# A change to a kernel

A Trainium2 kernel in raw Bass. Each change is traced through the code before it is run; then its result is given, and at the end why.

## The inputs

From the reference program:

~~~python
D_MODEL = 1024
BATCH = 1
SEQ = 256
DEPTH = 1
N_META = 16
S5_GROUP = 16
S5_GROUPS = 32
S5_WIDTH = S5_GROUP * S5_GROUPS
S5_STATE = 64
DT_MIN = 0.001
DT_MAX = 0.1
HG_HEADS = 4
HG_HEAD_DIM = 128
HG_WIDTH = HG_HEADS * HG_HEAD_DIM
CHUNK = 64
N_BRANCH = 2
IN_WIDTH = S5_WIDTH + 4 * HG_WIDTH + N_BRANCH * D_MODEL
IN_SPLITS = (S5_WIDTH, S5_WIDTH + HG_WIDTH, S5_WIDTH + 2 * HG_WIDTH,
             S5_WIDTH + 3 * HG_WIDTH, S5_WIDTH + 4 * HG_WIDTH)
N_EXPERTS = 32
TOP_K = 4
D_EXPERT = D_MODEL
SWIGLU_ALPHA = 1.702
SWIGLU_LIMIT = 7.0
MOE_BLOCK = 256
EPS = 1e-6
kernel_name = "hybrid_s5_hgrn2_moe_meta"
~~~

The reference program's inputs, by name, type and shape:

~~~text
x: float32 [1, 256, 1024]
meta_tokens: float32 [16, 1024]
norm1_gain: float32 [1, 1024]
w_in: float32 [1, 1024, 4608]
s5_lambda_re: float32 [1, 32, 64]
s5_lambda_im: float32 [1, 32, 64]
s5_log_dt: float32 [1, 32]
s5_b_re: float32 [1, 32, 64, 16]
s5_b_im: float32 [1, 32, 64, 16]
s5_c_re: float32 [1, 32, 16, 64]
s5_c_im: float32 [1, 32, 16, 64]
s5_d: float32 [1, 32, 16]
s5_w_glu: float32 [1, 512, 512]
hgrn_lb_logits: float32 [2, 512]
hgrn_norm_gain: float32 [1, 512]
w_branch_s5: float32 [1, 512, 1024]
w_branch_hgrn: float32 [1, 512, 1024]
w_out: float32 [1, 1024, 1024]
norm2_gain: float32 [1, 1024]
w_router: float32 [1, 1024, 32]
b_router: float32 [1, 32]
w_gate_up: float32 [1, 32, 1024, 2048]
b_gate_up: float32 [1, 32, 2048]
w_down: float32 [1, 32, 1024, 1024]
b_down: float32 [1, 32, 1024]
final_norm_gain: float32 [1024]
~~~

## The kernel

This version passes the check below. Parts that the changes do not touch are left out, as marked.

~~~python
from contextlib import ExitStack
import numpy as np
import concourse.bass as bass
from concourse import mybir
F32 = mybir.dt.float32
I32 = mybir.dt.int32
U32 = mybir.dt.uint32
ALU = mybir.AluOpType
ACT = mybir.ActivationFunctionType
AX = mybir.AxisListType.X
P = 128
META, SEQ = 16, 256
TOK = META + SEQ
D = 1024
KD = D // P
W5 = 512
KW = W5 // P
HEADS = 4
STATES = 32 * 64
ST = STATES // P
TT = SEQ // P
E = 32
TOPK = 4
SLOTS = 64
EXTRA = 16
ITEMS = E + EXTRA
UP, DOWN = 4, 2
PIECES = UP + DOWN
PC = 4096
PLACES = 8
ROUND = 4
HOME = [2, 4, 5, 7, 3, 6, 0, 1]
EPS = 1e-6
LIMIT = 7.0
LEVELS = [64, 32, 16, 8, 4, 2, 1]
MAGIC = 1.5 * 2.0 ** 23
TWO_PI = 6.2831850
GELU_C = 2 * 0.7978845608028654
C_ID, C_TRI, C_MASK = 0, P, 2 * P
C_T = C_MASK + len(LEVELS) * 64
C_IE = C_T + TOK
C_IS = C_IE + E
C_GC = C_IS + SLOTS
C_GB = C_GC + 2
C_PI = C_GB + 2
C_SEL = C_PI + 1
C_ALL = C_SEL + META
# ... lines 48 to 66 left out
def build(nc, a, out):
    with ExitStack() as ctx:
        def sb(name, shape, dt=F32):
            return ctx.enter_context(nc.sbuf_tensor(name, shape, dt))
        def sem(name):
            return ctx.enter_context(nc.semaphore(name))
        ring = sb("ring", [P, PLACES, PC])
        cst = sb("cst", [P, C_ALL])
        x = sb("x", [P, TT, D])
        gates = sb("gates", [P, 2 * KD, SEQ])
        w_mix = sb("w_mix", [P, 10240])
        ones = sb("ones", [P, P])
# ... lines 79 to 88 left out
        def at(t, lo, *dims):
            n = int(np.prod(dims))
            v = t[:, lo:lo + n]
            if len(dims) == 1:
                return v
            names = "abcd"[:len(dims)]
            return v.rearrange("p (%s) -> p %s" % (" ".join(names), " ".join(names)),
                               **{k: d for k, d in zip(names, dims)})
# ... lines 97 to 107 left out
        v_a = at(ringf, L1, TT, W5)
        ogT = at(ringf, L1 + 1024, KW, SEQ)
        blk = at(ringf, L1 + 2048, 4, 4, P)
        win = [at(ringf, s * 4096, KD, 512) for s in range(2)]
        qT = at(ringf, 2 * PC, KW, SEQ)
        kT = at(ringf, 2 * PC + 1024, KW, TOK)
        bT = at(ringf, 2 * PC + 2112, KW, TOK)
# ... lines 115 to 119 left out
        NT = TOK
# ... lines 121 to 142 left out
        M0 = B0
        y5 = at(ringf, M0, KW, SEQ)
        yt = at(ringf, M0 + 1024, KW, SEQ)
        g5 = at(ringf, M0 + 2048, KW, SEQ)
        fT = at(ringf, M0 + 3072, KW, TOK)
        sg = at(ringf, M0 + 4160, KW, SEQ)
        bc = at(ringf, M0 + 5184, 1024)
        kc = at(ringf, M0 + 6208, 1024)
# ... lines 151 to 162 left out
        o2 = at(w_mix, 0, 1024)
        yh = at(w_mix, 0, KW, SEQ)
        orn = at(w_mix, 1024, 1024)
        w_out = at(ringf, 0, KD, D)
        mrg = at(ringf, L0, KD, SEQ)
        w_glu = at(w_mix, 0, KW, W5)
        w_b5 = at(w_mix, 2048, KW, D)
        w_bh = at(w_mix, 6144, KW, D)
        x2 = at(w_mix, 0, TT, D)
        sumT = at(w_mix, 2048, KD, SEQ)
        xgT = at(w_mix, 4096, 2, 2, 2, SLOTS)
        xgS = at(w_mix, 8576, 512)
# ... lines 175 to 179 left out
        ysl = at(w_mix, 6656, 512)
        ctr = at(w_mix, 7168, SEQ)
        pick = at(w_mix, 7424, TT, SLOTS)
        pickw = at(w_mix, 7552, TT, 2, SLOTS)
        ohb = w_mix[0:2 * E, 7808:7808 + SLOTS]
        wrt = at(w_mix, 9472, KD, E)
# ... lines 186 to 190 left out
        ps = [ctx.enter_context(nc.psum_tensor(f"ps{i}", [P, 512], F32)) for i in range(8)]
# ... lines 192 to 203 left out
        half = rout[0:1, 626:628]
        slT = rout[0:E, 640:640 + SEQ]
        wtT = rout[0:E, 896:896 + SEQ]
        islot = at(rout, 1152, TT, ITEMS + 2)
        iwt = at(rout, 1256, TT, ITEMS + 2)
        slot, wt = ([table[:, t, 0:E] for t in range(TT)] for table in (islot, iwt))
        s = {}
        for n in """consts xload0 xload1 meta rows s5rows bload cload glu_w branch5_w branchh_w out_w expert_rows
# ... lines 212 to 223 left out
                    pick_ready gathered xg_ready gate_in gate_sg h_done
                    ct_mm ct_ready ysl_ready comb0 comb1 added0 added1 piece_used w_last xgs_ready xg_turned
                    grow_in down_bias last_sum
                    acol dch ach w_gate w_up ohb_ready h_turned hT_ready w_pickw var_in root_out""".split():
# ... lines 228 to 233 left out
        GROUPS = [0, 2, 1, 3, 4, 5, 6, 7, 8]
        NG = len(GROUPS)
        V_GROUP = 3
        SUM_PARTS = (NG, 0)
        PROJ = [(n, m) for n in range(NG) for m in range(3 if GROUPS[n] == V_GROUP else 4)]
        PROJ.insert(PROJ.index((V_GROUP + 1, 1)), SUM_PARTS)
        def load_piece(q, e, r):
            i, place = r % PIECES, r % PLACES
            src = gu_d[:, bass.ds(e * UP + i, 1), :] if i < UP else dn_d[:, bass.ds(e * DOWN + (i - UP), 1), :]
            q.dma_start(ring[:, HOME[place]:HOME[place] + 1, :], src).then_inc(landed[place], 16)
# ... lines 244 to 293 left out
            def load_round(q, last):
                e = None
                for r in range(PLACES, ROUND * PIECES + (0 if last else PLACES)):
                    if e is None or r % PIECES == 0:
                        e = sp.value_load(idx[0:1, bass.ds(q * ROUND + r // PIECES, 1)], min_val=0, max_val=E - 1)
                    sp.wait_ge(s["piece_used"], q * (ROUND * PIECES) + (r - PLACES + 1))
                    load_piece(sp, e, r)
            with sp.Fori(0, more_rounds) as q:
                load_round(q, False)
            load_round(more_rounds, True)
            for t in range(TT):
                sp.wait_ge(s["w_last"], t + 1)
                sp.dma_start(out.rearrange("b (t p) d -> p (b t) d", p=P)[:, t, :], x2[:, t, :]).then_inc(s["out_stored"], 16)
            sp.wait_ge(s["out_stored"], 16 * TT)
        @block.gpsimd
        def _(pool):
            nc.gpsimd.memset(ones[:, :], 1.0).then_inc(s["ones_set"], 1)
            z = slice(META, TOK)
            for i in range(ST):
                pool.wait_ge(s["scanned"], i + 1)
                if i >= 1:
                    pool.wait_ge(s["xim5"], i)
                if i >= 2:
                    pool.wait_ge(s["ysum"], i - 1)
                nc.gpsimd.tensor_tensor(out=pool_rot[0][:, z], in0=zre[:, z], in1=sinT[i % 2][:, z], op=ALU.mult)
                nc.gpsimd.tensor_tensor(out=pool_rot[1][:, z], in0=zim[:, z], in1=cosT[i % 2][:, z], op=ALU.mult)\
                    .then_inc(s["pool_turned"], 1)
                pool.wait_ge(s["pool_turned"], i + 1)
                nc.gpsimd.tensor_tensor(out=xim[i % 2][:, z], in0=pool_rot[0][:, z], in1=pool_rot[1][:, z], op=ALU.add)\
                    .then_inc(s["xim5"], 1)
        @block.scalar
        def _(act):
            n_ach = [0]
            def link(ins):
                n_ach[0] += 1
                ins.then_inc(s["ach"], 1)
                act.wait_ge(s["ach"], n_ach[0])
            def f(o, i, fn, **k):
                return nc.scalar.activation(o, i, fn, **k)
            act.dma_start(cst[:, :], a["shape_consts"]).then_inc(s["consts"], 16)
            act.dma_start(s5r[:, 0, :], a["s5_lambda_re"].rearrange("l (i g) p -> (l i) (g p)", g=2)).then_inc(s["s5rows"], 16)
            act.dma_start(s5r[:, 1, :], a["s5_lambda_im"].rearrange("l (i g) p -> (l i) (g p)", g=2)).then_inc(s["s5rows"], 16)
            act.dma_start(small[0:ST, 0:2], a["s5_log_dt"].rearrange("l (i g) -> (l i) g", g=2)).then_inc(s["s5rows"], 16)
            act.dma_start(bre, a["s5_b_re"].rearrange("l (i g) p h -> (g p) (l i) h", g=2)).then_inc(s["bload"], 16)
            act.dma_start(bim, a["s5_b_im"].rearrange("l (i g) p h -> (g p) (l i) h", g=2)).then_inc(s["bload"], 16)
            act.dma_start(cn[:, 0], a["s5_c_re"].rearrange("l (t g) h p -> (g h) (l t) p", t=4)).then_inc(s["cload"], 16)
            act.dma_start(cn[:, 1], a["s5_c_im"].rearrange("l (t g) h p -> (g h) (l t) p", t=4)).then_inc(s["cload"], 16)
            def root(n, v):
                act.wait_ge(s["var_in"], n)
                f(v, v, ACT.Sqrt).then_inc(s["root_out"], 1)
            for t in range(TT):
                root(1 + t, small[:, 4 + t:5 + t])
            root(3, small[0:META, 8:9])
            act.wait_ge(s["s5rows"], 48)
            f(small[0:ST, 2:4], small[0:ST, 0:2], ACT.Exp).then_inc(s["s5r_exp"], 1)
            act.wait_ge(s["s5r_v"], 1)
            f(s5r[:, 4, :], s5r[:, 2, :], ACT.Exp).then_inc(s["s5r_exp"], 1)
            act.wait_ge(s["s5r_ang"], 1)
            f(s5r[:, 6, :], s5r[:, 5, :], ACT.Sin, scale=TWO_PI).then_inc(s["s5r_sin"], 1)
            f(s5r[:, 7, :], s5r[:, 5, :], ACT.Sin, scale=TWO_PI / 2).then_inc(s["s5r_sin"], 1)
            def turns_of(i):
                if i >= 1:
                    act.wait_ge(s["rounded"], i)
                f(turns, steps, ACT.Identity, scale=s5c[:, 1, i:i + 1]).then_inc(s["ph"], 1)
            def sines_of(i):
                act.wait_ge(s["rounded"], i + 1)
                if i >= 2:
                    act.wait_ge(s["xs5"], i - 1)
                    act.wait_ge(s["xim5"], i - 1)
                f(sinT[i % 2], frac[i % 2], ACT.Sin, scale=-TWO_PI)
                if i >= 1:
                    act.wait_ge(s["sines"], i)
                link(f(absf, frac[i % 2], ACT.Abs))
                f(cosT[i % 2], absf, ACT.Sin, scale=-TWO_PI, bias=zero_c[:, 1:2]).then_inc(s["sines"], 1)
            n_proj = [0]
            def proj_copy(dst, rows=P):
                n = n_proj[0]
                n_proj[0] += 1
                act.wait_ge(s["proj"], n + 1)
                f(dst, ps[n % 2][0:rows, 0:dst.free_size()], ACT.Copy).then_inc(s["proj_free"], 1)
            for m in range(3):
                proj_copy(uT[:, m, :])
            act.wait_ge(s["s5cols_ready"], 1)
            act.wait_ge(s["consts"], 16)
            turns_of(0)
            turns_of(1)
            sines_of(0)
            proj_copy(uT[:, 3, :])
            dsts = [kT[:, m, :] for m in range(4)] + [qT[:, m, :] for m in range(4)]
            dsts += [v_a[:, 0, :], v_a[:, 1, :], v_parts] + [ogT[:, 0, :], (v_m[:, :], META)]
            dsts += [ogT[:, m, :] for m in range(1, 4)]
            dsts += [gates[:, m, :] for m in range(16)]
            def next_proj():
                d = dsts.pop(0)
                proj_copy(*d) if isinstance(d, tuple) else proj_copy(d)
            for i in range(ST):
                if i + 1 < ST:
                    sines_of(i + 1)
                if i + 2 < ST:
                    turns_of(i + 2)
                next_proj()
            act.wait_ge(s["gelu_in"], 1)
            f(yt, yt, ACT.Sigmoid, scale=GELU_C).then_inc(s["gelu_sig"], 1)
            act.wait_ge(s["acol"], 1)
            f(small[:, 20:24], small[:, 16:20], ACT.Sigmoid, scale=-1.0).then_inc(s["acol"], 1)
            f(fT, kT, ACT.Sigmoid).then_inc(s["f_sig"], 1)
            f(sg, qT, ACT.Sigmoid).then_inc(s["q_sig"], 1)
            next_proj()
            next_proj()
            act.wait_ge(s["kq_ready"], 1)
            act.wait_ge(s["glu_mm"], 1)
            for b in range(2):
                last = f(sg[:, 2 * b:2 * b + 2, :], ps[6 + b][:, :].rearrange("p (a n) -> p a n", a=2), ACT.Sigmoid)
            last.then_inc(s["glu_sig"], 1)
            act.wait_ge(s["g5_ready"], 1)
            f(yt, ogT[:, :, :], ACT.Sigmoid).then_inc(s["og_sig"], 1)
            act.wait_ge(s["f_ready"], 1)
            f(bT, fT, ACT.Ln).then_inc(s["logf"], 1)
            next_proj()
            next_proj()
            act.wait_ge(s["kh_in"], 1)
            f(kh, kh, ACT.Exp).then_inc(s["kh_exp"], 1)
            act.wait_ge(s["eb_in"], 1)
            f(eb, bc, ACT.Exp).then_inc(s["eb_out"], 1)
            for n in range(len(LEVELS)):
                act.wait_ge(s["decay_in"], n + 1)
                f(dec, dec, ACT.Exp).then_inc(s["decay_out"], 1)
                next_proj()
            while dsts:
                next_proj()
            act.wait_ge(s["proj_free"], len(PROJ))
            def gate_sigmoids(b):
                f(gates[:, 4 * b:4 * b + 4, :], gates[:, 4 * b:4 * b + 4, :], ACT.Sigmoid).then_inc(s["gate_sig"], 1)
            gate_sigmoids(0)
            gate_sigmoids(1)
            act.wait_ge(s["o_mm"], 1)
            for b in range(2):
                f(o2[:, 512 * b:512 * b + 512], ps[4 + b][:, :], ACT.Square).then_inc(s["o2_ready"], 1)
            act.wait_ge(s["ms_mm"], 1)
            f(rms[:, 0:8], ps[7][:, 0:8], ACT.Sqrt, scale=1.0 / P, bias=zero_c[:, 2:3]).then_inc(s["rms_out"], 1)
            gate_sigmoids(2)
            gate_sigmoids(3)
            for t in range(TT):
                for b in range(2):
                    act.wait_ge(s["sum_turned"], 2 * t + b + 1)
                    f(sumT[:, 4 * b:4 * b + 4, t * P:(t + 1) * P], ps[4 + 2 * t + b][:, :].rearrange("p (a n) -> p a n", a=4),
                      ACT.Copy).then_inc(s["sumT_ready"], 1)
                root(4 + t, small[:, 32 + t:33 + t])
                act.wait_ge(s["inv_ready"], t + 1)
                f(x2[:, t, :], x[:, t, :], ACT.Identity, scale=small[:, 34 + t:35 + t]).then_inc(s["x2_ready"], 1)
            act.wait_ge(s["logits_in"], TT)
            for t in range(TT):
                f(ex[t], lg[t], ACT.Exp, bias=nmx[t]).then_inc(s["exped"], 1)
            nc.scalar.preload_act_table(ACT.Sigmoid)
            def lay_gathered(w, bank):
                act.wait_ge(s["gathered"], w + 1)
                f(xgS, ps[bank][:, :], ACT.Copy).then_inc(s["xgs_ready"], 1)
            lay_gathered(0, 3)
            act.wait_ge(s["count_ready"], 1)
            n_items = act.value_load(idx[0:1, ITEMS:ITEMS + 1], min_val=E, max_val=ITEMS)
            def combine_parts(w):
                act.wait_ge(s["ct_mm"], w + 1)
                f(ctr, ps[5][:, 0:SEQ], ACT.Copy).then_inc(s["ct_ready"], 1)
            combine_parts(0)
            with act.Fori(0, n_items) as w:
                act.wait_ge(s["gate_in"], w + 1)
                f(sgm, gt, ACT.Sigmoid, scale=1.702).then_inc(s["gate_sg"], 1)
                lay_gathered(w + 1, 2)
                combine_parts(w + 1)
                act.wait_ge(s["piece_used"], (w + 1) * PIECES)
                f(ysl, ps[2][:, :], ACT.Copy).then_inc(s["ysl_ready"], 1)
            nc.scalar.preload_act_table(ACT.Sqrt)
            act.wait_ge(s["added1"], n_items + 1)
            for t in range(TT):
                act.wait_ge(s["last_sum"], t + 1)
                link(f(squares, x[:, t, :], ACT.Square, accum_out=small[:, 40 + t:41 + t]))
                f(small[:, 40 + t:41 + t], small[:, 40 + t:41 + t], ACT.Sqrt, scale=1.0 / D, bias=zero_c[:, 2:3])\
                    .then_inc(s["root_out"], 1)
        @block.tensor
        def _(pe):
            def mm(o, l, r, start, stop):
                return nc.tensor.matmul(o, l, r, start=start, stop=stop, skip_group_check=True)
            def tr(o, i, n=P):
                return nc.tensor.transpose(o, i, ident[0:n, 0:n])
            def keep_warm(n, bank=5):
                for _ in range(n):
                    mm(ps[bank][:, 0:P], ones[:, :], ones[:, :], True, True)
            pe.wait_ge(s["ones_set"], 1)
            keep_warm(30, 7)
            pe.wait_ge(s["consts"], 16)
            pe.wait_ge(s["rows"], 80)
            pe.wait_ge(s["grow_in"], 16)
            tr(ps[6][:, 0:32], prow[:, :], 32)
            for j in range(2):
                last = tr(ps[6][:, 32 + 4 * j:36 + 4 * j], grow[:, :].rearrange("p (c j) -> p j c", j=2)[:, j, :], 4)
            last.then_inc(s["rows_turned"], 1)
            for t in range(TT):
                pe.wait_ge(s["xs_ready"], t + 1)
                for k in range(KD):
                    last = tr(ps[2 * t + k // 4][:, (k % 4) * P:(k % 4 + 1) * P], (xs, xs2)[t][:, k * P:(k + 1) * P])
                last.then_inc(s["turned_x"], 1)
            pe.wait_ge(s["xs_ready"], 3)
            for k in range(KD):
                last = tr(ps[5][:, k * META:(k + 1) * META], xmn[:, k * P:(k + 1) * P], META)
            last.then_inc(s["turned_m"], 1)
            n_proj = [0]
            def proj_tile(n, m):
                q = n_proj[0]
                n_proj[0] += 1
                if (n, m) == SUM_PARTS:
                    pe.wait_ge(s["proj_free"], PROJ.index((V_GROUP, 2)) + 1)
                    mm(ps[q % 2][0:META, :], cst[:, C_SEL:C_SEL + META], v_parts, True, True).then_inc(s["proj"], 1)
                    return
                g = GROUPS[n]
                if m == 0:
                    pe.wait_ge(s["win%d" % (n % 2)], 16 * (n // 2 + 1))
                if q >= 2:
                    pe.wait_ge(s["proj_free"], q - 1)
                for k in range(KD):
                    if g == V_GROUP and m == 2:
                        last = mm(ps[q % 2][32 * (k % 4):32 * (k % 4 + 1), :], xnT[:, k, 0:32], win[n % 2][:, k, :],
                                  k < 4, k >= 4)
                    elif g == V_GROUP:
                        lo, hi = ((META, META + P), (META + P, TOK))[m]
                        last = mm(ps[q % 2][0:hi - lo, :], xnT[:, k, lo:hi], win[n % 2][:, k, :], k == 0, k == KD - 1)
                    else:
                        lo = 0 if g in (0, 2) else META
                        last = mm(ps[q % 2][:, 0:TOK - lo], win[n % 2][:, k, m * P:(m + 1) * P], xnT[:, k, lo:TOK],
                                  k == 0, k == KD - 1)
                last.then_inc(s["proj"], 1)
            def bu(i):
                if i >= 2:
                    pe.wait_ge(s["bu_free"], i - 1)
                r = 32 * (i % 4)
                for c in range(2):
                    last = mm(ps[2 + 2 * (i % 2) + c][:, 0:TOK], blk[r:r + 32, c, i // 4, :], uT[r:r + 32, i // 4, :], True, True)
                last.then_inc(s["bu"], 1)
            def y_of(i):
                pe.wait_ge(s["xs5"], i + 1)
                pe.wait_ge(s["xim5"], i + 1)
                r, t = 32 * (i % 4), i // 4
                o = ps[6 + t // 2][r:r + 32, (t % 2) * SEQ:(t % 2 + 1) * SEQ]
                mm(o, blk[:, 2, t, r:r + 32], xre[i % 2][:, META:TOK], True, False)
                mm(o, blk[:, 3, t, r:r + 32], xim[i % 2][:, META:TOK], False, True).then_inc(s["ysum"], 1)
            keep_warm(5, 7)
            pe.wait_ge(s["xnT_ready"], 1)
            for m in range(3):
                proj_tile(0, m)
            pe.wait_ge(s["s5r_v"], 2)
            for j, row in enumerate((4, 5, 2, 3)):
                last = tr(ps[7][:, j * ST:(j + 1) * ST], s5r[:, row, :], ST)
            last.then_inc(s["s5rows_turned"], 1)
            proj_tile(0, 3)
            pe.wait_ge(s["bz_ready"], 1)
            for c in range(2):
                for t in range(4):
                    last = tr(ps[2 + c][:, t * P:(t + 1) * P], bz[:, c, t, :])
            last.then_inc(s["b_turned"], 1)
            for c in range(2):
                for t in range(4):
                    last = tr(ps[4 + c][:, t * P:(t + 1) * P], cz[:, c, t, :])
            last.then_inc(s["c_turned"], 1)
            tiles = PROJ[4:]
            pe.wait_ge(s["b_laid"], 1)
            pe.wait_ge(s["proj_free"], 4)
            bu(0)
            pe.wait_ge(s["c_laid"], 1)
            bu(1)
            for i in range(ST):
                proj_tile(*tiles.pop(0))
                if i + 2 < ST:
                    bu(i + 2)
                y_of(i)
            for _ in range(2):
                proj_tile(*tiles.pop(0))
            pe.wait_ge(s["glu_w"], 16)
            pe.wait_ge(s["g5_ready"], 1)
            for m in range(KW):
                for k in range(KW):
                    last = mm(ps[6 + m // 2][:, (m % 2) * SEQ:(m % 2 + 1) * SEQ], w_glu[:, k, m * P:(m + 1) * P], g5[:, k, :],
                              k == 0 and m % 2 == 0, k == KW - 1)
            last.then_inc(s["glu_mm"], 1)
            for _ in range(3):
                proj_tile(*tiles.pop(0))
            pe.wait_ge(s["kh_ready"], 1)
            pe.wait_ge(s["glu_sig"], 1)
            for h in range(HEADS):
                tr(ps[6][0:META, h * P:(h + 1) * P], kh[:, h, 0:META])
                last = tr(ps[7][:, h * P:(h + 1) * P], kh[:, h, META:META + P])
            last.then_inc(s["kh_turned"], 1)
            pe.wait_ge(s["kq_ready"], 2)
            for j in range(8):
                last = mm(ps[4 + j // 4][:, (j % 4) * P:(j % 4 + 1) * P], kc[:, j * P:(j + 1) * P],
                          qT.rearrange("p a b -> p (a b)")[:, j * P:(j + 1) * P], j % 4 == 0, j % 4 == 3)
            last.then_inc(s["diag_mm"], 1)
            for n, m in enumerate(LEVELS):
                pe.wait_ge(s["level_in"], n + 1)
                if n >= 2:
                    pe.wait_ge(s["level_used"], n - 1)
                for j in range(8):
                    col = qk[:, j * P:(j + 1) * P]
                    right = col.rearrange("p (b m) -> p b m", m=2 * m)[:, :, m:2 * m]
                    last = mm(ps[2 + n % 2][:, j * 64:(j + 1) * 64], col, right, j == 0, j == 7)
                last.then_inc(s["level_mm"], 1)
                proj_tile(*tiles.pop(0))
                if n == 2:
                    pe.wait_ge(s["khT_ready"], 1)
                    for h in range(HEADS):
                        hs = slice(h * P, (h + 1) * P)
                        mm(ps[6][:, hs], khTm[:, hs], v_m[:, hs], h == 0, h == 3)
                        last = mm(ps[7][:, hs], khT[:, h, :], v_a[:, 0, hs], h == 0, h == 3)
                    last.then_inc(s["st_mm"], 1)
            while tiles:
                proj_tile(*tiles.pop(0))
            pe.wait_ge(s["qe_ready"], 1)
            pe.wait_ge(s["st1_ready"], 1)
            pe.wait_ge(s["stot_ready"], 1)
            for h in range(HEADS):
                for c in range(TT):
                    j = 2 * h + c
                    o = ps[4 + j // 4][:, (j % 4) * P:(j % 4 + 1) * P]
                    mm(o, (st0, st1)[c][:, h, :], qe[:, j * P:(j + 1) * P], j % 4 == 0, False)
                    last = mm(o, v_a[:, c, h * P:(h + 1) * P], stot[:, j, :], False, j % 4 == 3)
            last.then_inc(s["o_mm"], 1)
            def branch(br, b):
                w, y = ((w_b5, y5), (w_bh, yh))[br]
                for j in range(2):
                    m = 2 * b + j
                    for k in range(KW):
                        last = mm(ps[4 * br + b][:, j * SEQ:(j + 1) * SEQ], w[:, k, m * P:(m + 1) * P], y[:, k, :],
                                  k == 0 and j == 0, k == KW - 1)
                    last.then_inc(s["br_mm"], 1)
            pe.wait_ge(s["branch5_w"], 16)
            pe.wait_ge(s["y5_ready"], 1)
            pe.wait_ge(s["proj_free"], len(PROJ))
            pe.wait_ge(s["level_used"], 7)
            branch(0, 0)
            pe.wait_ge(s["o2_ready"], 2)
            for j in range(8):
                last = mm(ps[7][:, j:j + 1], o2[:, j * P:(j + 1) * P], ones[:, 0:1], j == 0, j == 7)
            last.then_inc(s["ms_mm"], 1)
            branch(0, 1)
            pe.wait_ge(s["diag_ready"], 1)
            for b in range(2):
                last = mm(ps[6 + b][:, :], ones[:, :], dgs[:, 512 * b:512 * b + 512], True, True)
            last.then_inc(s["inv_mm"], 1)
            branch(0, 2)
            branch(0, 3)
            pe.wait_ge(s["branchh_w"], 16)
            pe.wait_ge(s["yh_ready"], 2)
            for b in range(4):
                branch(1, b)
            def times_w_out(t, b):
                for k in range(KD):
                    if t == 0 and b == 0 and k % 2 == 0:
                        pe.wait_ge(s["mrg_ready"], k // 2 + 1)
                    last = mm(ps[2 * t + b][:, :], mrg[:, k, t * P:(t + 1) * P], w_out[:, k, 512 * b:512 * b + 512],
                              k == 0, k == KD - 1)
                last.then_inc(s["wo_mm"], 1)
            def turn_sum(t, b):
                pe.wait_ge(s["mixed"], 2 * t + b + 1)
                for k in range(4):
                    last = tr(ps[4 + 2 * t + b][:, k * P:(k + 1) * P], x[:, t, (4 * b + k) * P:(4 * b + k + 1) * P])
                last.then_inc(s["sum_turned"], 1)
            def logit_parts(t):
                pe.wait_ge(s["sumT_ready"], 2 * t + 2)
                o = [ps[t][E * q:E * (q + 1), 0:P] for q in range(4)]
                for k in range(KD):
                    last = mm(o[k % 4], wrt[:, k, :], sumT[:, k, t * P:(t + 1) * P], k < 4, k >= 4)
                last.then_inc(s["parts_mm"], 1)
            def turn_logits(t):
                pe.wait_ge(s["parts_ready"], t + 1)
                tr(ps[4 + 2 * t][:, 0:P], lgq[:, t, :]).then_inc(s["logit_mm"], 1)
            pe.wait_ge(s["out_w"], 16)
            times_w_out(0, 0)
            times_w_out(0, 1)
            turn_sum(0, 0)
            times_w_out(1, 0)
            turn_sum(0, 1)
            times_w_out(1, 1)
            turn_sum(1, 0)
            pe.wait_ge(s["wrt_ready"], 1)
            logit_parts(0)
            turn_sum(1, 1)
            turn_logits(0)
            logit_parts(1)
            turn_logits(1)
            keep_warm(12)
            pe.wait_ge(s["mask_ready"], 1)
            mm(ps[0][:, 0:E], tri, mask[0], True, True)
            mm(ps[1][:, 0:E], tri, mask[1], True, False)
            mm(ps[1][:, 0:E], ones[:, :], mask[0], False, True)
            for t in range(TT):
                last = mm(ps[2][0:E, 0:1], mask[t], ones[:, 0:1], t == 0, t == TT - 1)
            last.then_inc(s["rank_mm"], 1)
            keep_warm(3)
            pe.wait_ge(s["slot_ready"], 1)
            for t in range(TT):
                tr(ps[7][0:E, t * P:(t + 1) * P], slot[t])
                last = tr(ps[7][0:E, (2 + t) * P:(3 + t) * P], wt[t])
            last.then_inc(s["tr_mm"], 1)
            pe.wait_ge(s["cnt_ready"], 1)
            mm(ps[2][0:E, 1:2], tri[0:E, 0:E], cx, True, True)
            mm(ps[2][0:1, 2:3], ones[0:E, 0:1], cx, True, True).then_inc(s["start_mm"], 1)
            def gather(w, bank):
                pe.wait_ge(s["pick_ready"], w + 1)
                for t in range(TT):
                    for h in range(2):
                        last = mm(ps[bank][SLOTS * h:SLOTS * (h + 1), :], pick[:, t, :], x2[:, t, 512 * h:512 * h + 512],
                                  t == 0, t == TT - 1)
                last.then_inc(s["gathered"], 1)
            def turn_gathered(w, bank):
                pe.wait_ge(s["xgs_ready"], w + 1)
                for b in range(2):
                    for j in range(2):
                        part = xgS[:, 256 * b:256 * (b + 1)].rearrange("p (c j) -> p j c", j=2)[:, j, :]
                        last = tr(ps[bank][:, (2 * b + j) * P:(2 * b + j + 1) * P], part)
                last.then_inc(s["xg_turned"], 1)
            def turn_last(w1):
                pe.wait_ge(s["w_pickw"], w1)
                pe.wait_ge(s["added1"], w1)
                for t in range(TT):
                    last = tr(ps[5][:, t * P:(t + 1) * P], pickw[:, t, :, :].rearrange("p a b -> p (a b)"))
                last.then_inc(s["ct_mm"], 1)
            def add_last(w):
                pe.wait_ge(s["ct_ready"], w + 1)
                pe.wait_ge(s["ysl_ready"], w + 1)
                pe.wait_ge(s["added1"], w + 1)
                for t, sm in ((0, "comb0"), (1, "comb1")):
                    for b in range(2):
                        hs = slice(SLOTS * b, SLOTS * (b + 1))
                        last = mm(ps[(6, 4)[t] + b][:, :], ctr[hs, t * P:(t + 1) * P], ysl[hs, :], True, True)
                    last.then_inc(s[sm], 1)
            pe.wait_ge(s["x2_ready"], TT)
            gather(0, 3)
            pe.wait_ge(s["oh_ready"], 1)
            further = oh[:, E:ITEMS]
            for t in range(TT):
                o = ps[6][:, P * t:P * (t + 1)]
                mm(o[:, 0:EXTRA], slT[:, t * P:(t + 1) * P], further, True, False)
                mm(o[:, 0:EXTRA], neg, ohc, False, True)
                mm(o[:, 64:64 + EXTRA], wtT[:, t * P:(t + 1) * P], further, True, True)
            mm(ps[7][0:1, 0:EXTRA], cst[0:E, C_PI:C_PI + 1], further, True, True).then_inc(s["item_mm"], 1)
            turn_gathered(0, 4)
            pe.wait_ge(s["expert_rows"], 32)
            turn_last(1)
            pe.wait_ge(s["down_bias"], 32)
            pe.wait_ge(s["count_ready"], 1)
            n_rounds = pe.value_load(idx[0:1, ITEMS + 2:ITEMS + 3], min_val=E // ROUND, max_val=ITEMS // ROUND)
            def item(quad, m):
                w = pe.snap(quad * ROUND + m)
                def place(i):
                    r = m * PIECES + i
                    pe.wait_ge(landed[r % PLACES], quad * (ROUND * PIECES // PLACES * 16) + 16 * (r // PLACES + 1))
                    return ring[:, HOME[r % PLACES], :]
                pe.wait_ge(s["xg_ready"], w + 1)
                pe.wait_ge(s["ohb_ready"], w + 1)
                for g in range(2):
                    rows = slice(E * g, E * (g + 1))
                    bv = bgu[rows, :].rearrange("p (h f g) -> p g h f", h=2, g=2)
                    for h in range(2):
                        last = mm(ps[g][SLOTS * h:SLOTS * (h + 1), :], ohb[rows, :], bv[:, g, h, :], True, False)
                last.then_inc(s["ohb_used"], 1)
                for i in range(UP):
                    piece = place(i).rearrange("p (j h f g) -> p j g h f", j=2, h=2, g=2)
                    for j in range(2):
                        for g in range(2):
                            for h in range(2):
                                last = mm(ps[g][SLOTS * h:SLOTS * (h + 1), :], xgT[:, i % 2, j, i // 2, :], piece[:, j, g, h, :],
                                          False, i == UP - 1 and j == 1)
                    last.then_inc(s["piece_used"], 1)
                add_last(w)
                gather(pe.snap(w + 1), 2)
                pe.wait_ge(s["h_done"], w + 1)
                for c in range(4):
                    last = tr(ps[3][:, c * P:(c + 1) * P], up.rearrange("p (c q) -> p q c", q=4)[:, c, :])
                last.then_inc(s["h_turned"], 1)
                turn_gathered(pe.snap(w + 1), 1)
                pe.wait_ge(s["hT_ready"], w + 1)
                for i in range(DOWN):
                    piece = place(UP + i)
                    for c in range(4):
                        for h in range(2):
                            last = mm(ps[2][SLOTS * h:SLOTS * (h + 1), :], hT[:, c, i, :],
                                      piece[:, c * D + 512 * h:c * D + 512 * h + 512], i == 0 and c == 0, i == DOWN - 1 and c == 3)
                    last.then_inc(s["piece_used"], 1)
                    if i == 0:
                        turn_last(pe.snap(w + 2))
            with pe.Fori(0, n_rounds) as quad:
                for m in range(ROUND):
                    item(quad, m)
            add_last(n_rounds * ROUND)
        @block.vector
        def _(dve):
            n_dch = [0]
            V = nc.vector
            def link(ins):
                n_dch[0] += 1
                ins.then_inc(s["dch"], 1)
                dve.wait_ge(s["dch"], n_dch[0])
            def tt(o, i0, i1, op):
                return V.tensor_tensor(out=o, in0=i0, in1=i1, op=op)
            def ts(o, i, s1, s2, op0, op1=None):
                return V.tensor_scalar(o, i, s1, s2, op0, op1) if op1 is not None else V.tensor_scalar(o, i, s1, None, op0)
            def stt(o, i0, sc, i1, op0, op1):
                return V.scalar_tensor_tensor(out=o, in0=i0, scalar=sc, in1=i1, op0=op0, op1=op1)
            def wide(col, n):
                return col.unsqueeze(2).to_broadcast([col.shape[0], col.shape[1], n])
            MU, AD, SU = ALU.mult, ALU.add, ALU.subtract
            V.memset(zero_c[:, 0:1], 0.0)
            V.memset(zero_c[:, 2:3], EPS)
            link(V.memset(zero_c[:, 1:2], float(np.float32(np.pi / 2))))
            for t in range(TT):
                dve.wait_ge(s["xload%d" % t], 16)
                link(V.tensor_tensor_reduce((xs, xs2)[t], x[:, t, :], x[:, t, :], 1.0, 0.0, MU, AD, small[:, 4 + t:5 + t]))
                ts(small[:, 4 + t:5 + t], small[:, 4 + t:5 + t], 1.0 / D, EPS, MU, AD).then_inc(s["var_in"], 1)
            for t in range(TT):
                dve.wait_ge(s["root_out"], t + 1)
                link(V.reciprocal(small[:, 6 + t:7 + t], small[:, 4 + t:5 + t]))
                ts((xs, xs2)[t], x[:, t, :], small[:, 6 + t:7 + t], None, MU).then_inc(s["xs_ready"], 1)
            dve.wait_ge(s["meta"], 16)
            link(V.tensor_tensor_reduce(xmn, xm[:, :], xm[:, :], 1.0, 0.0, MU, AD, small[0:META, 8:9]))
            ts(small[0:META, 8:9], small[0:META, 8:9], 1.0 / D, EPS, MU, AD).then_inc(s["var_in"], 1)
            dve.wait_ge(s["root_out"], 3)
            link(V.reciprocal(small[0:META, 9:10], small[0:META, 8:9]))
            ts(xmn, xm[:, :], small[0:META, 9:10], None, MU).then_inc(s["xs_ready"], 1)
            dve.wait_ge(s["rows_turned"], 1)
            link(V.tensor_copy(pcol[:, 0:32], ps[6][:, 0:32]))
            link(V.tensor_copy(pcol[:, 32:40].rearrange("p (b j h) -> p b j h", b=2, j=2),
                               ps[6][:, 32:40].rearrange("p (j h b) -> p b j h", j=2, h=2)))
            gain_x = pcol[:, 32:40]
            gain1, gain2 = pcol[:, 0:8], pcol[:, 8:16]
            for t in range(TT):
                dve.wait_ge(s["turned_x"], t + 1)
                for b in range(2):
                    tt(xnT[:, 4 * b:4 * b + 4, META + t * P:META + (t + 1) * P],
                       ps[2 * t + b][:, :].rearrange("p (a n) -> p a n", a=4), wide(gain1[:, 4 * b:4 * b + 4], P), MU)
            dve.wait_ge(s["turned_m"], 1)
            tt(xnT[:, :, 0:META], ps[5][:, 0:KD * META].rearrange("p (a n) -> p a n", a=KD), wide(gain1, META), MU)\
                .then_inc(s["xnT_ready"], 1)
            R = lambda j: s5r[:, j, :]
            R2 = lambda j: s5r[:, j, :].rearrange("p (g n) -> p g n", g=2)
            dt2 = wide(small[0:ST, 2:4], 64)
            dve.wait_ge(s["s5r_exp"], 1)
            tt(R2(2), R2(0), dt2, MU).then_inc(s["s5r_v"], 1)
            link(tt(R2(3), R2(1), dt2, MU))
            link(ts(R(6), R(3), float(1 / (2 * np.pi)), MAGIC, MU, AD))
            link(ts(R(6), R(6), MAGIC, None, SU))
            c1 = 6.28125
            c2 = float(np.float32(2 * np.pi - c1) // 2 ** -19 * 2 ** -19)
            c3 = float(2 * np.pi - c1 - c2)
            for c in (c1, c2, c3):
                link(stt(R(3), R(6), -c, R(3), MU, AD))
            link(ts(R(5), R(3), float(1 / (2 * np.pi)), 0.5, MU, ALU.min))
            ts(R(5), R(5), -0.5, None, ALU.max).then_inc(s["s5r_ang"], 1)
            dve.wait_ge(s["s5r_exp"], 2)
            dve.wait_ge(s["s5r_sin"], 2)
            link(tt(R(7), R(7), R(7), MU))
            link(tt(R(7), R(7), R(4), MU))
            link(stt(R(7), R(7), -2.0, R(4), MU, AD))
            link(ts(R(7), R(7), -1.0, None, AD))
            link(tt(R(6), R(6), R(4), MU))
            q1, q2, q3 = s5q[:, 0, :], s5q[:, 1, :], s5q[:, 2, :]
            tt(q1, R(0), R(0), MU)
            link(tt(q2, R(1), R(1), MU))
            link(tt(q1, q1, q2, AD))
            link(V.reciprocal(q1, q1))
            tt(q2, R(7), R(0), MU)
            link(tt(q3, R(6), R(1), MU))
            link(tt(q2, q2, q3, AD))
            link(tt(R(2), q2, q1, MU))
            tt(q2, R(6), R(0), MU)
            link(tt(q3, R(7), R(1), MU))
            link(tt(q2, q2, q3, SU))
            tt(R(3), q2, q1, MU).then_inc(s["s5r_v"], 1)
            dve.wait_ge(s["s5rows_turned"], 1)
            V.tensor_copy(s5c[:, :, :], ps[7][:, 0:4 * ST].rearrange("p (a n) -> p a n", a=4)).then_inc(s["s5cols_ready"], 1)
            dve.wait_ge(s["s5cols_ready"], 1)
# ... lines 872 to 889 left out
            def fraction(i):
                dve.wait_ge(s["ph"], i + 1)
                if i >= 2:
                    dve.wait_ge(s["sines"], i - 1)
                link(ts(rnd, turns, MAGIC, None, AD))
                stt(frac[i % 2], rnd, MAGIC, turns, SU, SU).then_inc(s["rounded"], 1)
# ... lines 896 to 933 left out
            for t in range(KW):
                last = stt(y5[:, t, :], uT[:, t, META:TOK], pcol[:, 28 + t:29 + t],
                           ps[6 + t // 2][:, (t % 2) * SEQ:(t % 2 + 1) * SEQ], MU, AD)
            link(last)
            link(tt(yt, y5, y5, MU))
# ... lines 939 to 971 left out
            def level_decay(n):
                m = LEVELS[n]
                if n >= 1:
                    dve.wait_ge(s["level_in"], n)
                b = bc.rearrange("p (c m) -> p c m", m=2 * m)
                d = dec.rearrange("p (c m) -> p c m", m=2 * m)
                mid = b[:, :, m - 1:m].to_broadcast([P, 1024 // (2 * m), m])
                tt(d[:, :, 0:m], mid, b[:, :, 0:m], SU)
                tt(d[:, :, m:2 * m], b[:, :, m:2 * m], mid, SU).then_inc(s["decay_in"], 1)
# ... lines 981 to 1024 left out
            for h in range(HEADS):
                last = stt(st1[:, h, :], st0[:, h, :], eb[:, h * SEQ + P - 1:h * SEQ + P], ps[7][:, h * P:(h + 1) * P], MU, AD)
            last.then_inc(s["st1_ready"], 1)
            for b in range(2):
# ... lines 1029 to 1032 left out
            def merge(br, b):
                dve.wait_ge(s["gate_sig"], 2 * br + 2)
                dve.wait_ge(s["br_mm"], 8 * br + 2 * b + 2)
                return tt((mrg[:, 2 * b:2 * b + 2, :], gates[:, KD + 2 * b:KD + 2 * b + 2, :])[br],
                          ps[4 * br + b][:, :].rearrange("p (a n) -> p a n", a=2),
                          gates[:, br * KD + 2 * b:br * KD + 2 * b + 2, :], MU)
# ... lines 1039 to 1054 left out
            V.memset(ysl, 0.0).then_inc(s["ysl_ready"], 1)
            V.memset(pickw, 0.0)
            def add_mixers(t, b):
                dve.wait_ge(s["wo_mm"], 2 * t + b + 1)
                return tt(x[:, t, 512 * b:512 * b + 512], ps[2 * t + b][:, :], x[:, t, 512 * b:512 * b + 512], AD)
            def second_norm(t):
                link(V.tensor_tensor_reduce(x2[:, t, :], x[:, t, :], x[:, t, :], 1.0, 0.0, MU, AD, small[:, 32 + t:33 + t]))
                ts(small[:, 32 + t:33 + t], small[:, 32 + t:33 + t], 1.0 / D, EPS, MU, AD).then_inc(s["var_in"], 1)
                dve.wait_ge(s["root_out"], 4 + t)
                V.reciprocal(small[:, 34 + t:35 + t], small[:, 32 + t:33 + t]).then_inc(s["inv_ready"], 1)
            def take_parts(t):
                dve.wait_ge(s["parts_mm"], t + 1)
                V.tensor_copy(lgq[:, t, :], ps[t][:, 0:P]).then_inc(s["parts_ready"], 1)
            def sum_parts(t):
                dve.wait_ge(s["logit_mm"], t + 1)
                return V.tensor_reduce(ex[t], ps[4 + 2 * t][:, 0:P].rearrange("p (q e) -> p e q", q=4), AX, AD)
# ... lines 1071 to 1086 left out
            def picks(w):
                for t in range(TT):
                    last = ts(pick[:, t, :], iota_s, islot[:, t, bass.ds(w, 1)], None, ALU.is_equal)
                return last
# ... lines 1091 to 1130 left out
            for t in range(TT):
                last = V.tensor_copy(pickw[:, t, :, 0:E], wt[t].unsqueeze(1).to_broadcast([P, 2, E]))
            last.then_inc(s["w_pickw"], 1)
            dve.wait_ge(s["start_mm"], 1)
# ... lines 1135 to 1149 left out
            dve.wait_ge(s["tr_mm"], 1)
            V.tensor_copy(slT, ps[7][0:E, 0:SEQ])
            V.tensor_copy(wtT, ps[7][0:E, SEQ:2 * SEQ]).then_inc(s["oh_ready"], 1)
            dve.wait_ge(s["oh_ready"], 1)
            def take_gathered(w, bank):
                dve.wait_ge(s["xg_turned"], w + 1)
                tt(xgT.rearrange("p b j h n -> p (b j h) n"), ps[bank][:, :].rearrange("p (a n) -> p a n", a=KD),
                   wide(gain_x, SLOTS), MU).then_inc(s["xg_ready"], 1)
            def add_item(w):
                for t in range(TT):
                    dve.wait_ge(s[("comb0", "comb1")[t]], w + 1)
                    for b in range(2):
                        last = tt(x[:, t, 512 * b:512 * b + 512], ps[(6, 4)[t] + b][:, :], x[:, t, 512 * b:512 * b + 512], AD)
                last.then_inc(s["added1"], 1)
            def expert_of(w):
                return V.tensor_copy(ohb, oh_both[:, bass.ds(w, 1)].to_broadcast([2 * E, SLOTS]))
# ... lines 1166 to 1168 left out
            for t in range(TT):
                V.tensor_copy(islot[:, t, E:ITEMS], ps[6][:, P * t:P * t + EXTRA])
                last = V.tensor_copy(iwt[:, t, E:ITEMS], ps[6][:, P * t + 64:P * t + 64 + EXTRA])
            last.then_inc(s["added1"], 1)
            take_gathered(0, 4)
            dve.wait_ge(s["added1"], 1)
            n_items = dve.value_load(idx[0:1, ITEMS:ITEMS + 1], min_val=E, max_val=ITEMS)
            with dve.Fori(0, n_items) as w:
# ... lines 1177 to 1188 left out
                for t in range(TT):
                    for h in range(2):
                        last = ts(pickw[:, t, h, :], iota_s, islot[:, t, bass.ds(w, 1)], iwt[:, t, bass.ds(w, 1)],
                                  ALU.is_equal, MU)
                last.then_inc(s["w_pickw"], 1)
# ... lines 1194 to 1208 left out
_INS = ["x", "meta_tokens", "norm1_gain", "w_in", "s5_lambda_re", "s5_lambda_im", "s5_log_dt", "s5_b_re",
# ... lines 1210 to 1212 left out
def kernel(**inputs):
# ... lines 1214 to 1219 left out
    for n, v in arrays.items():
        feeds[f"in_{n}"] = v
        views[n] = nc.dram_tensor(f"in_{n}", v.shape, mybir.dt.from_np(v.dtype), kind="ExternalInput").ap()
    out = nc.dram_tensor("out_0", (1, SEQ, D), F32, kind="ExternalOutput").ap()
# ... lines 1224 to 1227 left out
~~~

## The check

Each version is built for the chip and then run in the instruction-level simulator with its race detector on. The run must end, and the outputs must be finite and agree with the reference within bounds. A version can fail by a data race, a semaphore race, a deadlock, NaN or inf, wrong values, a read of memory that it has not written, or a refusal by the build. The simulator fills memory that was never written with NaN and refuses most reads of bytes that still belong to an earlier tile.

## Change 1, to the kernel above

~~~diff
--- before.py
+++ after.py
@@ -453,7 +453,7 @@
             n_items = act.value_load(idx[0:1, ITEMS:ITEMS + 1], min_val=E, max_val=ITEMS)
             def combine_parts(w):
                 act.wait_ge(s["ct_mm"], w + 1)
-                f(ctr, ps[5][:, 0:SEQ], ACT.Copy).then_inc(s["ct_ready"], 1)
+                f(ctr, ps[3][:, 0:SEQ], ACT.Copy).then_inc(s["ct_ready"], 1)
             combine_parts(0)
             with act.Fori(0, n_items) as w:
                 act.wait_ge(s["gate_in"], w + 1)
@@ -711,9 +711,8 @@
                 last.then_inc(s["xg_turned"], 1)
             def turn_last(w1):
                 pe.wait_ge(s["w_pickw"], w1)
-                pe.wait_ge(s["added1"], w1)
                 for t in range(TT):
-                    last = tr(ps[5][:, t * P:(t + 1) * P], pickw[:, t, :, :].rearrange("p a b -> p (a b)"))
+                    last = tr(ps[3][:, t * P:(t + 1) * P], pickw[:, t, :, :].rearrange("p a b -> p (a b)"))
                 last.then_inc(s["ct_mm"], 1)
             def add_last(w):
                 pe.wait_ge(s["ct_ready"], w + 1)
~~~

### Trace

1. The diff in order.
   - ACT `combine_parts`: source of the `ctr` copy moves from `ps[5][:, 0:SEQ]` to `ps[3][:, 0:SEQ]`; `ct_mm` and `ct_ready` counts unchanged.
   - PE `turn_last`: `pe.wait_ge(s["added1"], w1)` is removed.
   - PE `turn_last`: destination of the two transposes moves from `ps[5]` to `ps[3]`, columns 0:256; `ct_mm` still increments once.

2. Legality. `ps[3]` is a [128, 512] F32 PSUM tensor like `ps[5]`. Two 128-column transposes fill 0:256 and ACT reads 0:256, so every read column is written. Shapes and engines are unchanged.

3. Other printed users of `ps[3]` in this phase: `gather(0, 3)` on PE, `lay_gathered(0, 3)` on ACT, and the h transposes `tr(ps[3][:, c * P:(c + 1) * P], ...)` on PE, which cover all 512 columns. The copy that makes `hT` is left out (lines 1177 to 1188). Its completion is `hT_ready`.

4. Before the loop: can `turn_last(1)` overwrite gathered data not yet copied? PE runs `gather(0, 3)`, then `turn_gathered(0, 4)`, whose first line waits `xgs_ready >= 1`. That increment is on the ACT copy out of `ps[3]`. Only then comes `turn_last(1)`, which waits `w_pickw >= 1`. ACT reads `ps[3]` again in `combine_parts(0)` after `ct_mm >= 1`. Ordered both ways.

5. Item w=0: can the h transposes hit `ps[3]` while ACT still copies it? `add_last(0)` stands earlier in the item and waits `ct_ready >= 1`, which `combine_parts(0)` gives on completion. The transposes follow on the same queue, so the bank is free.

6. Later in item 0: `hT_ready >= 1` is waited before the down matmuls; these read both `hT[:, c, 0, :]` and `hT[:, c, 1, :]` with no other wait, so one increment per item must cover the whole `hT`. Only after the i=0 down matmuls does `turn_last(2)` write `ps[3]`. The reader of the h transposes is finished. ACT then runs `combine_parts(1)` after `ct_mm >= 2`, giving `ct_ready = 2`.

7. Middle trip, w=10: `add_last(10)` waits `ct_ready >= 11`, from `combine_parts(10)`, which followed `turn_last(11)` in item 9. Then h transposes, `hT_ready >= 11`, `turn_last(12)`. The bank alternates h, ct, h, ct, each change behind a wait. Down writes `ps[2]` and the next bias and up matmuls write `ps[0]` and `ps[1]`, so nobody else enters bank 3 while ACT copies.

8. What did the removed wait guard? `add_last` writes `ps[(6, 4)[t] + b]`, so t=1, b=1 is `ps[5]`; `add_item` reads it and increments `added1`. Starting from 1, `add_item(w)` brings it to w+2, exactly what `turn_last(w + 2)` waited for. With the destination in bank 3 that hazard is gone. Reuse of banks 4 to 7 by `add_last` still has its own `pe.wait_ge(s["added1"], w + 1)`, which also covers the first use of `ps[6]` after the item tables are copied.

9. Did it also guard `ctr`? `combine_parts(w + 1)` overwrites `ctr` after `ct_mm >= w+2`, while `add_last(w)` reads `ctr` as stationary. Those matmuls precede `turn_last(w + 2)` on PE. The Trainium skill's TensorE page says MATMULs start and complete in program order, with only LDWEIGHTS pulled ahead; a transpose is a matmul there. So `ct_mm` firing implies the `ctr` reads are done. `ysl` is likewise rewritten after `piece_used >= 6(w+1)`, a still later PE matmul.

10. `pickw`: PE still waits `w_pickw >= w1` before reading. For the overwrite the DVE waits are partly left out, but the removed wait held PE, not DVE, so it never protected that side.

11. Last trip, N items: item N-1 issues `turn_last(N + 1)` with `w_pickw >= N+1`, reached by the DVE loop at w=N-1. ACT's `combine_parts(N)` gives `ct_ready = N+1`, and the trailing `add_last(N)` waits that, `ysl_ready >= N+1` and `added1 >= N+1`. All are met. Removing a wait adds no cycle, and no increment was dropped, so counts elsewhere hold.

12. Weighing: the riskiest new access is `turn_last(w + 2)` writing bank 3 just after the h transposes were read; `pe.wait_ge(s["hT_ready"], w + 1)` closes it, and `ct_ready` in `add_last` closes the reverse. The forecast is a pass, with the unseen `hT` copy as the remaining uncertainty.

Verdict before the run: it passes the check (chance of passing: 93 in 100).

### Result

The version passed the check. It also gave the right result on a Trainium2 chip.

## Why change 1 passed

A near version failed with a data race:

~~~text
PsumBankConflict: PSUM bank conflict (core 0): PE WRITE(ps5) and the earlier DVE READ(ps5) both use PSUM bank 5, partitions 0-31, and nothing orders them: the earlier instruction is DVE instruction #490 and engine PE is only synchronized with DVE instructions through #485.
Prior Instruction I-3334 : DVE TensorTensor out=[dt.float32@x_set+1536:[[2048, 128], [1, 512]]] in=[dt.float32@ps5_set:[[512, 128], [1, 512]], dt.float32@x_set+1536:[[2048, 128], [1, 512]]] op=AluOpType.add  update:S[added1]++1
[cut]
~~~

From that version to this one:

~~~diff
--- before.py
+++ after.py
@@ -454,5 +454,5 @@
             def combine_parts(w):
                 act.wait_ge(s["ct_mm"], w + 1)
-                f(ctr, ps[5][:, 0:SEQ], ACT.Copy).then_inc(s["ct_ready"], 1)
+                f(ctr, ps[3][:, 0:SEQ], ACT.Copy).then_inc(s["ct_ready"], 1)
             combine_parts(0)
             with act.Fori(0, n_items) as w:
@@ -713,5 +713,5 @@
                 pe.wait_ge(s["w_pickw"], w1)
                 for t in range(TT):
-                    last = tr(ps[5][:, t * P:(t + 1) * P], pickw[:, t, :, :].rearrange("p a b -> p (a b)"))
+                    last = tr(ps[3][:, t * P:(t + 1) * P], pickw[:, t, :, :].rearrange("p a b -> p (a b)"))
                 last.then_inc(s["ct_mm"], 1)
             def add_last(w):
~~~

The removed `pe.wait_ge(s["added1"], w1)` kept `turn_last` from writing `ps[5]` before the Vector engine had read it. `add_last` puts its t=1, b=1 product in `ps[(6, 4)[t] + b]`, which is `ps[5]`, and `add_item` reads it into `x[:, 1, 512:1024]`. The near version drops the wait but keeps `tr(ps[5]...` as destination. Its message names that pair: a PE write of ps5 against the DVE add out of `ps5_set` that updates `added1`, the increment the dropped wait had counted.

Here the transposes go to `ps[3]`, so that pair no longer shares a bank. Bank 3 could have broken instead, because each item also transposes h into it. Two waits order the alternation: `pe.wait_ge(s["hT_ready"], w + 1)` stands before `turn_last(pe.snap(w + 2))`, and `pe.wait_ge(s["ct_ready"], w + 1)` in `add_last(w)` stands before the next h transposes. The first use is ordered by `xgs_ready`, waited in `turn_gathered(0, 4)`.

The rule, that two engines may not touch one PSUM bank and quadrant unordered, is in the message and on the Trainium skill's PSUM page. The copy behind `hT_ready` is left out.

The trace in hindsight. Steps 4 to 8 decided it: step 8 names the bank 5 read that the removed wait guarded, and steps 4 to 7 order bank 3. One clause is false: step 6 says that the down matmuls read both parts of `hT` with no other wait, but `place` waits on `landed` for each piece and `turn_last` waits on `w_pickw` between the two, so the printed lines do not force its inference that `hT_ready` covers the whole `hT`. Recounted: `added1` starts at 1 from the item tables and reaches w+2 after `add_item(w)`, matching the old wait of `turn_last(w + 2)`. Steps 6, 7 and 10 rest partly on the left-out Vector lines: the `hT` copy with its increment, and the waits before `pickw` is rewritten. The pass settles these for the simulator, and the right result on the chip agrees.

To carry over. When a wait is removed and a PSUM result moves to another bank, find which reader of the old bank the wait guarded, then check that every other use of the new bank is ordered before and after it by waits that remain.
